# A change to a kernel

A Trainium2 kernel in raw Bass. Each change is traced through the code before it is run; then its result is given, and at the end why.

## The inputs

From the reference program:

~~~python
D_MODEL = 1024
BATCH = 1
SEQ = 256
DEPTH = 2
HEAD_DIM = 64
ROT_DIM = HEAD_DIM // 4
ROPE_THETA = 500000.0
NORM_EPS = 1e-6
Q_BLOCK = 128
D_FF = 2816
NEG_INF = -1e30
A_GROUPS = 4
A_CHUNK = 128
A_WIDTH = A_GROUPS * HEAD_DIM
B_HEADS = 12
B_KV_HEADS = 3
B_WIDTH = B_HEADS * HEAD_DIM
B_KV_WIDTH = B_KV_HEADS * HEAD_DIM
CMP_LEN = 32
CMP_STRIDE = 16
CMP_HIDDEN = 256
SLC_BLOCK = 64
SLC_TOPN = 8
WINDOW = 512
N_BRANCH = 3
FORCE_SCORE = 1e4
C_HEADS = 8
C_WIDTH = C_HEADS * HEAD_DIM
IDX_HEADS = 4
IDX_DIM = 32
IDX_ROT = IDX_DIM // 4
DSA_TOPK = 256
D_HEADS = 8
D_WIDTH = D_HEADS * HEAD_DIM
MOBA_BLOCK = 256
MOBA_TOPK = 3
EVEN_SPLITS = (2 * A_WIDTH, B_WIDTH) + (B_KV_WIDTH,) * 6 + (B_HEADS * N_BRANCH,)
ODD_SPLITS = (C_WIDTH, HEAD_DIM, HEAD_DIM, IDX_HEADS * IDX_DIM, IDX_DIM, IDX_HEADS, D_WIDTH, D_WIDTH, D_WIDTH)
EVEN_IN = sum(EVEN_SPLITS)
ODD_IN = sum(ODD_SPLITS)
MIX_OUT = A_WIDTH + B_WIDTH
N_EVEN = (DEPTH + 1) // 2
N_ODD = DEPTH // 2
RWKV_HEADS = 8
def setup_inputs(seed=0):
    out = dict(first_inputs(seed))
    for name, value in second_inputs(seed + 1).items():
        if name != "x":
            out[name + "_2"] = value
    return out
def setup_inputs(seed=0):
    import zlib
    import numpy as np
    out = dict(_drawn_inputs(seed))
    spreads = {}
    factors = {'rwkv_ln_g_2': 4.416,
     'rwkv_ln_b_2': 2.934,
     'vres_b_2': 81.53,
     'mla_q_norm_g_2': 8.0,
     'mla_kv_norm_g_2': 5.687,
     'mla_qk_norm_q_2': 8.0,
     'mla_qk_norm_k_2': 8.0,
     'gdn_norm_g_2': 3.225,
     'vres_mu_2': 8.0,
     'vres_down_2': 4.417,
     'vres_up_2': 4.374,
     'ple_norm_g_2': 2.668}
    for name, (base, spread) in spreads.items():
        noise = np.random.default_rng([zlib.crc32(name.encode()), seed]).standard_normal(out[name].shape)
        drawn = base * np.exp(spread * noise) if base else spread * noise
        out[name] = jnp.asarray(drawn.astype(out[name].dtype))
    for name, factor in factors.items():
        out[name] = (out[name] * factor).astype(out[name].dtype)
    return out
~~~

## The kernel

This version passes the check below. Parts that the changes do not touch are left out, as marked.

~~~python
from collections import namedtuple
from contextlib import ExitStack
import numpy as np
import concourse.bass as bass
from concourse import mybir
F32 = mybir.dt.float32
BF16 = mybir.dt.bfloat16
I32 = mybir.dt.int32
U32 = mybir.dt.uint32
ALU = mybir.AluOpType
ACT = mybir.ActivationFunctionType
AX = mybir.AxisListType.X
P = 128
S = 256
# ... lines 15 to 17 left out
HD = 64
# ... lines 19 to 30 left out
def constant_table():
    r = np.arange(P)
    row, col = r[:, None], r[None, :]
    parts = {}
    parts["ident"] = (row == col)
    parts["zero"] = np.zeros((P, P))
    parts["hide"] = np.where(col > row, BIG, 0.0)
    parts["incl"] = (row <= col)
    parts["strict"] = (row < col)
    parts["after"] = (row > col)
    parts["block16"] = (row // 16 == col // 16)
    parts["strict16"] = parts["block16"] & (row < col)
    parts["ident16"] = (row % 16 == r[None, :16])
    parts["level4"] = (row // 32 == col // 32) & (row // 16 % 2 == 0) & (col // 16 % 2 == 1)
    halves = lambda v: (np.ascontiguousarray(v, np.float32).view(np.uint32) >> 16).astype(np.uint16).view(np.float32)
    parts["zero_halves"] = halves(parts["zero"])
    parts["hide_halves"] = halves(parts["hide"])
# ... lines 48 to 56 stand in the diff
    parts["cmp_hide"] = np.where(end <= t, 0.0, BIG).reshape(P, -1)
    parts["cmp_any"] = (t >= 31).reshape(P, -1)
    rope = lambda theta, n: np.float32(theta) ** (-np.arange(0, n, 2, dtype=np.float32) / np.float32(n))
    parts["freq"] = np.broadcast_to(np.concatenate([rope(500000.0, 16), rope(500000.0, 8)]), (P, 12))
# ... lines 61 to 63 left out
    where, at = {}, 0
    for name, a in parts.items():
        parts[name] = np.asarray(a, np.float32).reshape(P, -1)
        where[name] = (at, parts[name].shape[1])
        at += parts[name].shape[1]
    return np.ascontiguousarray(np.concatenate(list(parts.values()), axis=1)), where
def columns(v):
    return np.asarray(v).reshape(-1, P).T
def column_table(inp):
    parts = {}
# ... lines 74 to 84 left out
        parts[name] = a.reshape(16, 2 * HD).T
    parts["sgu_b"] = np.asarray(inp["ev_sgu_b"][0]).T
    where, at = {}, 0
# ... lines 88 to 90 left out
    return np.ascontiguousarray(np.concatenate([np.asarray(a) for a in parts.values()], axis=1)), where
def row_table(inp):
    parts = {"sgu_norm": inp["ev_sgu_norm"][0], "final_norm": inp["final_norm"]}
# ... lines 94 to 97 left out
    where, at = {}, 0
# ... lines 99 to 101 left out
    return np.ascontiguousarray(np.concatenate([np.asarray(a).ravel() for a in parts.values()])[None]), where
# ... lines 103 to 105 left out
def pack_chunks(w, widths):
    out, at = [], 0
# ... lines 108 to 111 left out
    return np.concatenate(out)
# ... lines 113 to 125 left out
def even_columns():
# ... lines 127 to 129 left out
    return np.concatenate([kc, pairs[5][:HD], vc, pairs[5][HD:], a, ks, kw, pairs[:5].ravel(), vs, vw, gl])
def even_rows():
    heads = np.arange(A_WIDTH, D).reshape(2, 6, HD).transpose(1, 0, 2)
    return np.concatenate([np.arange(A_WIDTH), heads.ravel()])
def odd_columns():
    qc, kc, vc, qi, ki, wi, qd, kd, vd = (np.arange(n) + at for at, n in zip(
        (0, 512, 576, 640, 768, 800, 804, 1316, 1828), (512, 64, 64, 128, 32, 4, 512, 512, 512)))
    return np.concatenate([qi, ki, wi, kc, vc, qd, kd, qc, vd])
def merge_chunks(w_gate, branches, w_out):
# ... lines 139 to 142 left out
    return np.concatenate([np.ascontiguousarray(w).ravel() for w in out])
# ... lines 144 to 156 left out
def mixture_stream(gate, up, down, last):
    out = np.empty((len(mixture_units()) + 4, P, QUAD, BANK), np.float32)
    for at, (group, kind, i) in enumerate(mixture_units()):
        q, g = group // GROUPS, group % GROUPS
        for j in range(QUAD):
            e = q * QUAD + j
            if kind == "up":
                rows, cols = slice(i * P, (i + 1) * P), slice(g * S, (g + 1) * S)
                out[at, :, j, 0:S], out[at, :, j, S:2 * S] = gate[e, rows, cols], up[e, rows, cols]
            else:
                rows = slice(g * S + i % 2 * P, g * S + (i % 2 + 1) * P)
# ... lines 168 to 170 left out
        for half in range(2):
            out[len(mixture_units()) + 2 * c + half] = w[:, 4 * half:4 * half + 4]
    return out.reshape(-1, P, QUAD * BANK)
def lay_out(inp):
# ... lines 175 to 177 left out
    a["positions"] = np.concatenate([g["positions"].reshape(TB, P).T, g["positions_2"].reshape(TB, P).T], axis=1)
# ... lines 179 to 186 left out
    a["ffn_w"] = np.concatenate(ffn)
# ... lines 188 to 193 left out
    a["cmp_w1"] = np.concatenate([pack(g[f"ev_cmp_w1_{x}"][0]).reshape(P, -1) for x in "kv"], axis=1)
    w2k, w2v = (pack(g[f"ev_cmp_w2_{x}"][0]) for x in "kv")
    a["cmp_w2"] = np.concatenate([np.concatenate([w2k, w2k], axis=2).reshape(P, -1), w2v.reshape(P, -1)], axis=1)
    for i in range(2):
# ... lines 198 to 200 left out
        a[f"feat_w{i}"] = pack_chunks(np.concatenate(rwkv + [w[:, c[2]:c[3]]], axis=1), FEAT_CHUNKS)
        a[f"tok_w{i}"] = pack_chunks(np.concatenate([w[:, c[1]:c[2]], w[:, c[3]:c[4]], w[:, c[4]:c[5]]], axis=1), TOK_CHUNKS)
        a[f"merge_w{i}"] = merge_chunks(w[:, c[5]:c[6]], [g[f"w_br_{b}_2"][i] for b in ("rwkv", "mla", "gdn")], g["w_out_2"][i])
        a[f"lora_up{i}"] = np.concatenate([np.concatenate([g["rwkv_w_up_2"][i], g["rwkv_a_up_2"][i]], axis=0), g["rwkv_g_up_2"][i]], axis=1)
# ... lines 205 to 212 left out
    a["repeat"] = np.concatenate([np.arange(P)[:, None] == np.arange(P)[None, :] // 16 * 16 + i for i in range(1, 16)],
                                 axis=1).astype(np.float32)
    a["router"] = pack(g["moe_router_2"][0]).reshape(P, -1)
    return {k: np.ascontiguousarray(v) for k, v in a.items()}
class Program:
    def __init__(self, nc, inp, tables):
# ... lines 219 to 222 left out
        self.before = None
# ... lines 224 to 228 left out
        self.cols = sb("columns", inp["cols"].shape[1])
# ... lines 230 to 240 left out
        self.psum = self.ctx.enter_context(nc.psum_tensor("psum", [P, 8, BANK], F32))
# ... lines 242 to 247 left out
        self.ident = self.const("ident")
    def const(self, name):
        at, n = self.const_at[name]
        return self.consts[:, at:at + n]
    def col(self, name):
        at, n = self.col_at[name]
        return self.cols[:, at:at + n]
    def load(self, name, dst, src, queue=None):
# ... lines 256 to 258 left out
        (queue or self.queue).dma_start(dst, src).then_inc(loaded, 16)
        self.loads[name] = loaded, count + 16
    def load_row(self, dst, name, queue=None, group=None):
        at, n = self.row_at[name]
# ... lines 263 to 268 left out
    def solo(self, engine, steps, loads=()):
# ... lines 270 to 277 left out
        self.prog = prog
# ... lines 279 to 297 left out
        self.prog.before = self
# ... lines 299 to 307 left out
    def __init__(self, prog, at=0):
        self.prog, self.at = prog, at
# ... lines 310 to 321 left out
class Weights:
    def __init__(self, prog, pieces):
        self.prog, self.pieces = prog, pieces
        self.arrived = {}
    def buffer(self, i):
        src, at = self.pieces[i]
        return self.prog.ring[:, at:at + src.shape[1]] if isinstance(at, int) else at
# ... lines 329 to 341 left out
def chunk_weights(prog, flat, widths, places, kt=KT):
    pieces, at = [], 0
# ... lines 344 to 353 left out
    slots, sums = FFN_LAYOUTS[layout]
# ... lines 355 to 359 left out
    w.slots, w.sums, w.down = slots, sums, total + 1
    return w
def transposes(prog, sources, dst, width=P, gains=None):
# ... lines 363 to 394 left out
class Head:
    def __init__(self, prog, ph, xn, gain, scaled=True, rows=None, rstd=None):
        self.prog, self.xn, self.gain, self.scaled = prog, xn, gain, scaled
        self.rows, self.rstd = (prog.x, prog.rstd) if rows is None else (rows, rstd)
        self.piece_scaled, self.turned = ph.semaphore("piece_scaled"), ph.semaphore("turned")
        self.turned_by = [ph.semaphore("xT_by_scalar"), ph.semaphore("xT_by_vector")]
    def on_tensor(self, pe):
        prog = self.prog
        src = self.xn if self.scaled else prog.x
        for j in range(4):
            for b in range(TB):
                if self.scaled:
                    pe.wait_ge(self.piece_scaled, TB * j + b + 1)
                for i in range(2):
                    k = 2 * j + i
                    last = pe.transpose(prog.psum[:, 4 + j, i * S + b * P:i * S + (b + 1) * P],
                                        src[:, b, k * P:(k + 1) * P], prog.ident)
# ... lines 412 to 415 left out
    def on_vector(self, dve):
        prog = self.prog
        if self.scaled:
            for j in range(4):
                for b in range(TB):
                    c = slice(j * S, (j + 1) * S)
# ... lines 422 to 431 left out
        prog = self.prog
# ... lines 433 to 438 left out
class Tail:
    def __init__(self, prog, ph, junk, order=None):
        self.prog, self.junk = prog, junk
        self.order = order or [(b, n) for b in range(TB) for n in range(2)]
        self.added, self.squared = ph.semaphore("added"), ph.semaphore("squared")
        self.mean_ready, self.rooted, self.rstd_ready = (ph.semaphore(n) for n in ("mean_ready", "rooted", "rstd_ready"))
    def on_scalar(self, act):
        prog = self.prog
        act.activation(prog.warm, prog.ident[:, 0:1], ACT.Sqrt)
# ... lines 448 to 453 left out
        act.wait_ge(self.mean_ready, 1)
        act.activation(prog.mean, prog.mean, ACT.Sqrt).then_inc(self.rooted, 1)
    def on_vector(self, dve):
        prog = self.prog
        dve.wait_ge(self.squared, 2 * TB)
        dve.scalar_tensor_tensor(prog.mean, prog.ssq[:, :, 0], EPS, prog.ssq[:, :, 1], ALU.add, ALU.add)\
           .then_inc(self.mean_ready, 1)
        dve.wait_ge(self.rooted, 1)
        dve.reciprocal(prog.rstd, prog.mean).then_inc(self.rstd_ready, 1)
class TwoNorms:
    def __init__(self, prog, ph, junk, order, gain, rows):
        self.prog, self.junk, self.order, self.gain, self.rows = prog, junk, order, gain, rows
        self.added, self.squared = ph.semaphore("added"), ph.semaphore("squared")
        self.gained, self.gained_squared = ph.semaphore("gained"), ph.semaphore("gained_squared")
        self.means_ready, self.rooted, self.rstds_ready = (ph.semaphore(n) for n in ("means_ready", "rooted", "rstds_ready"))
    def on_scalar(self, act):
        prog = self.prog
        act.activation(prog.warm, prog.ident[:, 0:1], ACT.Sqrt)
# ... lines 472 to 483 left out
        act.activation(prog.two_rstds, prog.two_means, ACT.Sqrt).then_inc(self.rooted, 1)
    def gain_on_vector(self, dve, i):
        b, n = self.order[i]
        cols = slice(n * BANK, (n + 1) * BANK)
        dve.wait_ge(self.added, i + 1)
        dve.tensor_tensor(self.rows[:, b, cols], self.prog.x[:, b, cols], self.gain[:, cols], ALU.mult).then_inc(self.gained, 1)
    def means_on_vector(self, dve):
        prog = self.prog
        first, both = prog.two_means[:, 0:2], prog.two_means[:, 2:4]
# ... lines 493 to 500 left out
        dve.wait_ge(self.rooted, 1)
        dve.reciprocal(prog.two_rstds, prog.two_rstds).then_inc(self.rstds_ready, 1)
# ... lines 503 to 506 left out
        last = pe.transpose(prog.psum[:, bank, k * P:(k + 1) * P], prog.x[:, b, n * BANK + k * P:n * BANK + (k + 1) * P], prog.ident)
# ... lines 508 to 512 left out
class Exit:
    def __init__(self, prog, ph, junk, gain, banks, norm=True):
        self.prog, self.junk, self.gain, self.banks, self.norm = prog, junk, gain, banks, norm
        self.added, self.squared = ph.semaphore("added"), ph.semaphore("squared")
# ... lines 517 to 520 left out
    def on_scalar(self, act):
        prog = self.prog
        if self.norm:
            act.activation(prog.warm, prog.ident[:, 0:1], ACT.Sqrt)
# ... lines 525 to 533 left out
class Entry:
    def __init__(self, prog, ph, junk, gain, banks, blocks=LAST_ROWS, norm=True):
        self.prog, self.junk, self.gain, self.banks, self.blocks, self.norm = prog, junk, gain, banks, blocks, norm
        self.turned, self.copied = ph.semaphore("rows_turned"), ph.semaphore("rows_copied")
        self.squared, self.mean_ready, self.rooted, self.ready = (
            ph.semaphore(n) for n in ("entry_squared", "entry_mean_ready", "entry_rooted", "entry_rstd_ready"))
    def on_tensor(self, pe):
        for block, bank in zip(self.blocks, self.banks):
# ... lines 542 to 546 left out
        for i, ((b, n), bank) in enumerate(zip(self.blocks, self.banks)):
# ... lines 548 to 553 left out
    def on_scalar(self, act):
# ... lines 555 to 558 left out
        act.wait_ge(self.mean_ready, 1)
        act.activation(self.prog.mean, self.prog.mean, ACT.Sqrt).then_inc(self.rooted, 1)
    def mean_on_vector(self, dve):
        prog = self.prog
        dve.wait_ge(self.squared, len(self.blocks))
        dve.scalar_tensor_tensor(prog.mean, prog.ssq[:, :, 0], EPS, prog.ssq[:, :, 1], ALU.add, ALU.add).then_inc(self.mean_ready, 1)
    def invert_on_vector(self, dve):
        dve.wait_ge(self.rooted, 1)
        dve.reciprocal(self.prog.rstd, self.prog.mean).then_inc(self.ready, 1)
def stay_busy(prog, pe, bank, n):
    zeros = prog.const("zero").bitcast(BF16)[:, 0:P]
# ... lines 570 to 580 left out
def feed_forward(prog, weights, gain, factor=1.0, after=(), side=None, loads=None, meanwhile=None, fresh=False, exit_gain=None, then="rows", last_norm=None):
    total, psum, ring = FF_PAIRS, prog.psum, prog.ring
# ... lines 583 to 597 left out
        at = weights.slots[c % 3]
# ... lines 599 to 605 left out
    strip = lambda n: slice(32 * n, 32 * (n + 1))
    first_half, last_half = slice(0, KT // 2), slice(KT // 2, KT)
# ... lines 608 to 619 left out
    with prog.phase() as ph:
# ... lines 621 to 623 left out
        mixed, down_summed, settled = (ph.semaphore(n) for n in ("hidden_mixed", "down_summed", "settled"))
# ... lines 625 to 947 left out
class SevenProducts:
    def __init__(self, prog, ph, weights, lhsT, banks, mem, order=BLOCK_PRODUCTS):
        self.prog, self.weights, self.banks, self.order = prog, weights, banks, order
        low, high, half = slice(0, KT // 2), slice(KT // 2, KT), KT // 2
# ... lines 952 to 958 left out
        self.mixed, self.summed, self.made = (ph.semaphore(n) for n in ("rows_mixed", "weights_summed", "blocks_made"))
# ... lines 960 to 993 left out
class BlockedChunks:
    def __init__(self, prog, ph, weights, widths, z, bases, sums, mixes, temps):
        self.prog, self.weights, self.widths, self.z, self.bases, self.sums, self.temps = prog, weights, widths, z, bases, sums, temps
# ... lines 997 to 999 left out
        self.made, self.mixed, self.summed, self.p1_copied, self.posted, self.settled = (ph.semaphore(n) for n in (
# ... lines 1001 to 1007 left out
    def half(self, c):
        return self.widths[c] // 2
# ... lines 1010 to 1015 left out
        at = self.bases[c] + n * self.half(c)
# ... lines 1017 to 1067 left out
        act.activation(to, of, func, scale=self.prog.rstd[:, b:b + 1]).then_inc(self.settled, 1)
# ... lines 1069 to 1169 left out
        self.half = len(jobs[0])
# ... lines 1171 to 1177 left out
def attention(prog, groups, mem, ahead, between, plain=None):
# ... lines 1179 to 1181 left out
    least, sums = mem.take(4, 16), mem.take(4, 16)
    psum = prog.psum
# ... lines 1184 to 1192 left out
    with prog.phase() as ph:
# ... lines 1194 to 1264 left out
        def _(dve):
# ... lines 1266 to 1283 left out
            def weigh(i, g):
# ... lines 1285 to 1290 left out
                dve.reciprocal(inv, inv).then_inc(inverse, 1)
# ... lines 1292 to 1348 left out
    at, n = prog.const_at["hide_halves"]
# ... lines 1350 to 1354 left out
        per = pairs // (b + 1)
        for at in range(0, pairs, per):
# ... lines 1357 to 1364 left out
        self.prog = prog
        n1, n2 = prog.const_at["freq"][1], prog.const_at["freq2"][1]
        self.n1, self.n = n1, n1 + n2
        prog.cos = prog.rope[:, 0:TB * self.n].rearrange("p (b f) -> p b f", b=TB)
        prog.sin = prog.rope[:, TB * self.n:2 * TB * self.n].rearrange("p (b f) -> p b f", b=TB)
# ... lines 1370 to 1375 left out
        prog, pos, angle, turns, r, wrapped, n, n1 = self.prog, self.pos, self.angle, self.turns, self.r, self.wrapped, self.n, self.n1
# ... lines 1377 to 1427 left out
def heads_of(z, at, n, width=HD):
# ... lines 1429 to 1431 left out
def even_mixer(prog, w_in, w_out, w_next, exit_gain):
# ... lines 1433 to 1448 left out
    sums, hidden = mem.take(S), mem.take(2, P)
# ... lines 1450 to 1464 left out
    psum = prog.psum
    raw_pair = lambda b, p: z[:, b, Q5:Q5 + P] if p == 5 else z[:, b, Q0 + p * P:Q0 + (p + 1) * P]
    rot_pair = lambda b, p: rot[:, b, (16 if p == 5 else 6 + 2 * p) * HD:(18 if p == 5 else 8 + 2 * p) * HD]
    with prog.phase() as ph:
# ... lines 1469 to 1474 left out
        squared, mean_ready, rooted, scaled, mixed, gated_out = (
            ph.semaphore(n) for n in ("squared", "mean_ready", "rooted", "v_scaled", "mixed", "gated_out"))
# ... lines 1477 to 1568 left out
        def _(act):
# ... lines 1570 to 1592 left out
            act.wait_ge(mean_ready, 1)
            act.activation(scale, ssq, ACT.Sqrt).then_inc(rooted, 1)
# ... lines 1595 to 1626 left out
        def _(dve):
# ... lines 1628 to 1657 left out
            dve.tensor_tensor(wT, wT, spread(prog.const("incl").unsqueeze(1), 4, P), ALU.mult).then_inc(masked, 1)
# ... lines 1659 to 1675 left out
            dve.tensor_scalar(ssq, ssq, EPS, None, ALU.add).then_inc(mean_ready, 1)
            dve.wait_ge(blocks_of.settled, 12)
            rotate_to(do, prog, heads_of(z, KPOS, 8), heads_of(rot, 0, 8), 0, 8, work, rotated, 2)
            dve.wait_ge(rooted, 1)
# ... lines 1680 to 1737 left out
        rows, n = slice(b * P, (b + 1) * P), (b + 1) * P
        half = lambda x: slice(x * HD, (x + 1) * HD)
# ... lines 1740 to 1760 left out
def odd_mixer(prog, w_in, w_out, w_next, exit_gain):
# ... lines 1762 to 1777 left out
    at = prog.const_at["zero"][0]
    hide = lambda b: prog.consts[:, at + P - b * P:at + S]
    psum = prog.psum
    starts = np.cumsum([0] + ODD_CHUNKS).tolist()
    proj = lambda c, tb: psum[:, (2 * c + tb) % 4, 0:ODD_CHUNKS[c]]
    with prog.phase() as ph:
# ... lines 1784 to 1897 left out
        def _(dve):
# ... lines 1899 to 1921 left out
            for b in range(TB):
# ... lines 1923 to 1933 left out
                src = score[:, b, 0:n]
                for r in range(TOP // 8):
                    do(dve.max(top, src))
                    do(dve.match_replace(picked[:, b, 0:n], top, src, -3e38))
                    src = picked[:, b, 0:n]
# ... lines 1939 to 1946 left out
    half = lambda x: slice(x * HD, (x + 1) * HD)
# ... lines 1948 to 1958 left out
NH8 = 8
PAIRS = NH8 // 2
# ... lines 1961 to 1968 left out
def chains(prog, layer, kept, o, merge_weights):
    r, g, psum = kept.r, kept.g, prog.psum
    at = prog.const_at["incl"][0]
# ... lines 1972 to 1983 left out
    part, half, quarter = ([in_16(x_t[:, at:at + 4]), prog.arena[:, to * BANK:(to + 1) * BANK].rearrange("p (j t) -> p j t", j=16)]
                           for at, to in ((24, 4), (28, 3), (16, 1)))
# ... lines 1986 to 2020 left out
    with prog.phase() as ph:
# ... lines 2022 to 2045 left out
        def _(pe):
            def r_scores_of(pair):
# ... lines 2048 to 2052 left out
                for w in range(2):
                    for j in range(2):
                        rows = slice(j * HD, (j + 1) * HD)
# ... lines 2056 to 2068 left out
            def g_scores_of(k):
# ... lines 2070 to 2072 left out
                for j in range(4):
                    h = 4 * s + j
                    rows = slice(h % 2 * HD, h % 2 * HD + HD)
# ... lines 2076 to 2149 left out
            def second_to_64(c):
# ... lines 2151 to 2153 left out
                for j in range(16):
                    m = 16 * c + j
                    for blk in range(2):
                        rows = slice(64 * blk + 32, 64 * blk + 64)
# ... lines 2158 to 2161 left out
                    rows = slice(32, 64)
# ... lines 2163 to 2260 left out
            for pair in range(PAIRS):
# ... lines 2262 to 2351 left out
        def _(act):
# ... lines 2353 to 2381 left out
            def take_r(name, dst, src):
                act.wait_ge(r_made, R_MADE[name])
                act.activation(dst, src, ACT.Copy).then_inc(r_copied, 1)
# ... lines 2385 to 2424 left out
        def _(pool):
            def block_rows(name, matrices, v, rows, mask):
                return pool.tensor_tensor(name[rows, matrices, :], v[rows, :, rows],
                                          spread(prog.const(mask)[rows, rows].unsqueeze(1), v.shape[1], 32), ALU.mult)
            def diagonal_blocks(c):
                pool.wait_ge(r_masked, NH8 * c + NH8)
                for rows in rows_32:
                    block_rows(blocks[c], slice(0, 8), r_scores[:, c, :, 0, 1, :], rows, "strict16").then_inc(r_blocked, 1)
                for s in range(2):
                    pool.wait_ge(g_masked, 6 * (2 * c + s + 1))
                    for rows in rows_32:
                        block_rows(blocks[c], slice(8 + 4 * s, 12 + 4 * s), g_scores[:, c, 4 * s:4 * s + 4, 1, :], rows, "strict16")\
                            .then_inc(g_blocked, 1)
            def blocks_beside(c):
                for rows in rows_32:
                    block_rows(part[c], slice(0, 8), r_scores[:, c, :, 0, 1, :], rows, "level4").then_inc(part_ready, 1)
                    block_rows(part[c], slice(8, 16), g_scores[:, c, :, 1, :], rows, "level4").then_inc(part_ready, 1)
# ... lines 2442 to 2451 left out
        def _(dve):
# ... lines 2453 to 2489 left out
            def expand(q):
# ... lines 2491 to 2497 left out
                these = slice(4 * q, 4 * q + 4)
# ... lines 2499 to 2523 left out
            for c in range(TB):
                dve.tensor_copy(xc[:, mats(c), :], spread(prog.const("ident16").unsqueeze(1), 16, BASE)).then_inc(ready[c], 1)
# ... lines 2526 to 2570 left out
            dve.tensor_copy(state[:, 1], pairs_v(psum[:, 6, 0:PAIRS * HD])).then_inc(g_state_ready, 1)
            join_64(1)
            dve.wait_ge(r_made, R_MADE["state"])
            dve.tensor_tensor(state[:, 0], pairs_v(psum[:, 2, 0:PAIRS * HD]),
                              spread(r.join_scale.unsqueeze(2), PAIRS, HD), ALU.mult).then_inc(r_state_ready, 1)
# ... lines 2576 to 2589 left out
class BranchMemory:
    def __init__(self, prog, layer):
# ... lines 2592 to 2601 left out
        mem.at = self.free_at + 16 * P
# ... lines 2603 to 2607 left out
        self.kT, self.v_mla, self.state = shared.take(NH8, S), shared.take(TB, NH8 * HD), shared.take(2, PAIRS, HD)
# ... lines 2609 to 2611 left out
        self.mix, self.xv_low, self.r_rows, self.g_rows = shared.take(4, S), shared.take(S), shared.take(S), shared.take(2 * S)
        self.junk = self.g_rows
# ... lines 2614 to 2616 left out
        ra = mem.take(PAIRS, TB, 2, P)
        self.bk_at = mem.at
        bk, self.r_tok_at = mem.take(2, PAIRS, S), mem.at
        self.r_tok, gate = tokens(3), mem.take(TB, BANK)
        self.r = Rwkv(ra, bk, self.r_tok[:, 0], self.r_tok[:, 1], self.r_tok[:, 2], gate, mem.take(TB, NH8), mem.take(PAIRS))
        shared = Arena(prog, mem.at)
        self.g_at = mem.at
        qk = mem.take(PAIRS, TB, 2, P)
# ... lines 2625 to 2635 left out
        self.middle, self.first_scale, self.mu_left = early.take(PAIRS, TB, 1), early.take(PAIRS, TB), early.take(14)
# ... lines 2637 to 2643 left out
        at = self.r_tok_at + 3 * BANK
# ... lines 2645 to 2649 left out
        ring.at = 12288
# ... lines 2651 to 2662 left out
        self.rows = mem.take(2 * BANK)
# ... lines 2664 to 2667 left out
def prepare(prog, layer, feat, tok, gain, kept, v_first, normed=None):
    NOPE, PE_W, QK = 64, 32, 96
    psum, ident, cols = prog.psum, prog.ident, prog.col
# ... lines 2671 to 2679 left out
    mu, mu_left = cols(f"rwkv_mu_2{layer}"), kept.mu_left
    w = cols(f"gdn_conv_w_2{layer}")
# ... lines 2682 to 2689 stand in the diff
    LOG = float(np.exp(-0.5))
    ROOTS = dict(z=1, r=2, qk=3, g=4)
    SQUARES = dict(kk=1, z0=3, z1=5, gq=6, gk=7, q=8, k=9)
    TURNED = dict(v=0, b=2, k=3, gv=4, gk=6)
    with prog.phase() as ph:
        head = Head(prog, ph, kept.xn, gain) if normed is None else Head(prog, ph, kept.xn, gain, rows=normed, rstd=prog.two_rstds[:, 2:4])
        rows_normed = ph.semaphore("rows_normed")
        slot_full, scaled, shifted, conv_step, conv_done, z_copied = (ph.semaphore(n) for n in (
# ... lines 2698 to 2702 left out
        kk_made, kk_scaled, squared, rows_made, rows_spread, mean_ready, rooted, inverted = (ph.semaphore(n) for n in (
            "kk_made", "kk_scaled", "squared", "rows_made", "rows_spread", "mean_ready", "rooted", "inverted"))
# ... lines 2705 to 2730 left out
        def _(pe):
# ... lines 2732 to 2761 left out
            def turn(bank, src):
                for i in range(PAIRS):
                    last = pe.transpose(psum[:, bank, i * P:(i + 1) * P], src(i), ident)
                last.then_inc(blocks_turned, 1)
            def up(b):
                t = slice(b * P, (b + 1) * P)
# ... lines 2768 to 2773 left out
                    last = pe.matmul(psum[:, 4 + n, :], kept.cT[:, 2, t], kept.w_kv[:, n * BANK:(n + 1) * BANK],
                                     start=True, stop=True)
# ... lines 2776 to 2786 stand in the diff
            features(1, 1, 0)
            prog.wait_load(pe, f"lora{layer}")
# ... lines 2789 to 2816 left out
            if layer:
                pe.wait_ge(low_copied, 1)
                for i in range(4):
                    last = pe.matmul(psum[:, 4 + i // 2, i % 2 * S:(i % 2 + 1) * S], kept.vres_up[0:32, i * P:(i + 1) * P],
                                     kept.xv_low[0:32], start=True, stop=True)
# ... lines 2822 to 2828 stand in the diff
            pe.wait_ge(z_scaled, 4)
            for i in range(3):
# ... lines 2831 to 2836 left out
            pe.wait_ge(products_ready, 1)
            pe.wait_ge(kk_scaled, 2)
# ... lines 2839 to 2845 stand in the diff
            pe.wait_ge(shifted, 14)
            if layer:
# ... lines 2848 to 2872 left out
            for c in range(TB):
                pe.matmul(psum[:, 5, c * NH8:(c + 1) * NH8], prog.const("incl"), g.g[:, c, :], start=True, stop=True)
                last = pe.matmul(psum[:, 5, (TB + c) * NH8:(TB + c + 1) * NH8], prog.const("after"), g.g[:, c, :],
                                 start=True, stop=True)
            last.then_inc(sums_made, 1)
# ... lines 2878 to 2888 stand in the diff
            for b in range(TB):
                turn(4 + b, lambda i: conv[:, 8 + i, b * P:(b + 1) * P])
            turn(6, lambda i: g.qk[:, i, 0, 1, :])
            def turn_heads(n, bank):
                src = q_mla if n < 4 else k_mla
                for j in range(4):
                    last = pe.transpose(psum[0:QK, bank, j * P:(j + 1) * P], src[:, j % 2, 2 * (n % 4) + j // 2, :], ident)
# ... lines 2896 to 2914 left out
        def _(act):
# ... lines 2916 to 2979 left out
                copy(kept.xv_low[0:32], psum[0:32, 6, 0:S]).then_inc(low_copied, 1)
            act.wait_ge(mean_ready, ROOTS["z"])
# ... lines 2982 to 2988 stand in the diff
                    act.activation(kept.mix[:, i, :], psum[:, 4 + i // 2, i % 2 * S:(i % 2 + 1) * S], ACT.Sigmoid,
                                   bias=cols("vres_b_2")[:, i:i + 1]).then_inc(mix_taken, 1)
# ... lines 2991 to 3033 left out
            act.wait_ge(mean_ready, ROOTS["qk"])
            act.activation(kept.qk_stat, kept.qk_stat, ACT.Sqrt).then_inc(rooted, 1)
# ... lines 3036 to 3038 left out
            copy(kept.decayed.rearrange("p b h -> p (b h)"), psum[:, 5, 0:TB * NH8]).then_inc(sums_taken, 1)
            act.activation(g.grown.rearrange("p b h -> p (b h)"), psum[:, 5, 0:TB * NH8], ACT.Exp, scale=-1.0).then_inc(sums_taken, 1)
# ... lines 3041 to 3047 stand in the diff
                act.wait_ge(slot_full, 16 + b)
# ... lines 3049 to 3056 left out
        def _(pool):
# ... lines 3058 to 3086 left out
            pool.wait_ge(inverted, ROOTS["qk"])
# ... lines 3088 to 3100 left out
        def _(dve):
            do = Steps(dve, ph.semaphore("vector_step"))
            tt, stt, ts = dve.tensor_tensor, dve.scalar_tensor_tensor, dve.tensor_scalar
# ... lines 3104 to 3119 left out
            ts(mu_left, mu, -1.0, 1.0, ALU.mult, ALU.add).then_inc(mu_ready, 1)
# ... lines 3121 to 3127 left out
            for i in range(PAIRS):
                for c in range(TB):
                    t = slice(c * P, (c + 1) * P)
                    do(dve.tensor_tensor_scan(run[:, i, t], prog.const("ones"), decay[:, i, t], 0.0, ALU.mult, ALU.add))
            m = chunks(run)
            do(ts(kept.middle, m[:, :, :, P // 2 - 1:P // 2], -1.0, None, ALU.mult))
# ... lines 3134 to 3136 left out
            tt(m, m, spread(kept.middle, PAIRS, TB, P), ALU.add).then_inc(run_ready, 1)
            dve.wait_ge(squared, SQUARES["z1"])
            ts(kept.z_stat, kept.z_stat, EPS, None, ALU.add).then_inc(mean_ready, 1)
# ... lines 3140 to 3143 left out
            do2(ts(kept.sp, kept.pos, -1.0, None, ALU.mult))
            do2(tt(kept.sp, kept.sp, kept.pos, ALU.max))
            do2(ts(kept.pos, kept.pos, 0.0, None, ALU.max))
            do(stt(r.bk[:, 1], rate, 1.0, t4(cols(f"rwkv_k_a_2{layer}")), ALU.subtract, ALU.mult))
# ... lines 3148 to 3154 stand in the diff
            dve.wait_ge(inverted, ROOTS["z"])
            for b in range(TB):
# ... lines 3157 to 3163 stand in the diff
            for x in range(2):
                tt(kk[:, 2 * x:2 * x + 2, :], kk[:, 2 * x:2 * x + 2, :], psum[:, 6 + x, :].rearrange("p (j t) -> p j t", t=S),
# ... lines 3166 to 3209 left out
            ts(kept.qk_stat, kept.qk_stat, 1.0 / QK, EPS, ALU.mult, ALU.add).then_inc(mean_ready, 1)
            dve.wait_ge(rooted, ROOTS["qk"])
            dve.reciprocal(kept.qk_stat, kept.qk_stat).then_inc(inverted, 1)
            prog.wait_load(dve, f"branch_rows{layer}")
            dve.wait_ge(inverted, ROOTS["qk"])
# ... lines 3215 to 3224 stand in the diff
            do(tt(w1, x1, sin, ALU.mult), tt(w2, x2, sin, ALU.mult))
            do(tt(x1, x1, cos, ALU.mult), tt(x2, x2, cos, ALU.mult))
            do(tt(x1, x1, w2, ALU.subtract))
            tt(x2, x2, w1, ALU.add).then_inc(q_done, 1)
            dve.wait_ge(rows_spread, 2)
# ... lines 3230 to 3232 left out
            dve.wait_ge(rows_spread, 3)
# ... lines 3234 to 3244 left out
        self.prog, self.at = prog, 0
# ... lines 3246 to 3261 left out
        flat, pieces, at = prog.inp[f"merge_w{layer}"], [], 0
# ... lines 3263 to 3267 left out
def join_branches(prog, layer, kept, o, weights, small_loads, next_pieces, exit_gain=None):
    r, g, psum, ident = kept.r, kept.g, prog.psum, prog.ident
# ... lines 3270 to 3272 left out
    oT = Arena(prog, kept.free_at).take(3, PAIRS, S)
    t_sb, pT_sb = Arena(prog, kept.g_at).take(2, 2 * BANK), Arena(prog, kept.kept_at).take(2, 2 * BANK)
    state_at = kept.qT_at - 2 * PAIRS * HD
# ... lines 3276 to 3283 left out
    row = lambda n: spread(kept.rows[:, n * BANK:(n + 1) * BANK].unsqueeze(1), TB, BANK)
# ... lines 3285 to 3292 left out
    tiles = [(j, x, b) for j in range(2) for x in range(3) for b in range(TB)]
# ... lines 3294 to 3297 left out
    columns = FIRST_ROWS + LAST_ROWS
    adds_before = np.cumsum([0] + [x > 0 for j, x, b in tiles]).tolist()
    with prog.phase() as ph:
# ... lines 3301 to 3303 left out
        summed, centred, head_squared, head_mean, head_rooted, inverted, r_step, g_step, bonus_ready = (ph.semaphore(n) for n in (
            "summed", "centred", "head_squared", "head_mean", "head_rooted", "inverted", "r_step", "g_step", "bonus_ready"))
# ... lines 3306 to 3472 left out
        def _(act):
# ... lines 3474 to 3509 left out
            act.activation(stat, stat, ACT.Sqrt).then_inc(head_rooted, 1)
# ... lines 3511 to 3520 left out
        def _(pool):
# ... lines 3522 to 3529 left out
            pool.wait_ge(inverted, 1)
# ... lines 3531 to 3534 left out
        def _(dve):
# ... lines 3536 to 3550 left out
            def back(i):
# ... lines 3552 to 3554 left out
                dve.reciprocal(inv, inv).then_inc(inverse, 1)
# ... lines 3556 to 3601 left out
            dve.reciprocal(stat, stat).then_inc(inverted, 1)
            dve.wait_ge(inverted, 1)
# ... lines 3604 to 3606 left out
            dve.tensor_tensor(r_y, r_y, row(0), ALU.mult).then_inc(r_step, 1)
            dve.wait_ge(r_step, 2)
            dve.tensor_tensor(r_y, r_y, row(1), ALU.add).then_inc(r_step, 1)
# ... lines 3610 to 3636 left out
class Mixture:
    def __init__(self, prog, stream, gain, side):
        self.prog, self.stream, self.gain, self.side = prog, stream, gain, side
# ... lines 3640 to 3642 left out
        at = SLOT_AT[i % UNIT_SLOTS]
# ... lines 3644 to 3656 left out
    def run(self):
        prog, stream, gain, side, mem, router, slot = (
            self.prog, self.stream, self.gain, self.side, self.mem, self.router, self.slot)
        psum = prog.psum
# ... lines 3661 to 3663 left out
        W = QUAD * BLOCK * ROUNDS
        parts = mem.take(3 * TB * D // 2).bitcast(BF16).rearrange("p (m b d) -> p m b d", m=3, b=TB)
# ... lines 3666 to 3669 left out
        most, more = mem.take(1), mem.take(2)
        table_f, table = mem.take(MAX_PASSES + 1), mem.take(MAX_PASSES + 1).bitcast(I32)
        pick = mem.take(TB * W).bitcast(BF16).rearrange("p (b q w) -> p b q w", b=TB, q=2)
# ... lines 3673 to 3678 left out
        numbers = prog.const("iota")[:, 0:NE]
# ... lines 3680 to 3682 left out
        part = lambda j: slice(BLOCK * j, BLOCK * (j + 1))
# ... lines 3684 to 3704 left out
        with prog.phase() as ph:
# ... lines 3706 to 3746 left out
            def _(pe):
# ... lines 3748 to 3750 left out
                def gather(k, q):
                    for i in range(KT):
# ... lines 3753 to 3756 left out
                        for m in range(3):
                            for b in range(TB):
                                if q == 0 and i == 0 and m == 2:
                                    pe.wait_ge(low_ready, b + 1)
                                last = pe.matmul(psum[:, i, 0:W], parts[:, m, b, i * P:(i + 1) * P], pick[:, b, q, :],
# ... lines 3762 to 3852 left out
                pe.matmul(psum[:, 2, NE:3 * NE], prog.const("ones"), both, start=True, stop=False, skip_group_check=True)
                pe.matmul(psum[:, 2, NE:2 * NE], prog.const("strict"), taken[:, 1, :], start=False, stop=True, skip_group_check=True)
                pe.matmul(psum[:, 2, 2 * NE:3 * NE], prog.const("ones"), taken[:, 1, :], start=False, stop=True, skip_group_check=True)
                pe.matmul(psum[:, 2, 0:NE], prog.const("strict"), taken[:, 0, :], start=False, stop=True, skip_group_check=True)\
# ... lines 3857 to 4099 left out
class Embedding:
    def __init__(self, prog, layer):
        self.prog, self.layer, self.loaded = prog, layer, False
    def load_first(self, queue, mem):
        prog, layer = self.prog, self.layer
# ... lines 4105 to 4116 left out
        self.made, self.taken, self.summed, self.mean_ready, self.rooted, self.inverted, self.scaled = (
            ph.semaphore(n) for n in ("e_made", "e_taken", "e_summed", "e_mean_ready", "e_rooted", "e_inverted", "e_scaled"))
    def on_tensor(self, pe, b, bank, reused=True):
# ... lines 4120 to 4148 left out
        at = self.e[:, i // 2, i % 2 * BANK:(i % 2 + 1) * BANK]
# ... lines 4150 to 4154 left out
        act.activation(self.squares, at, ACT.Square, scale=float(D ** -0.5),
                       accum_out=self.ssq[:, i // 2, i % 2:i % 2 + 1]).then_inc(self.summed, 1)
    def mean_on_vector(self, dve):
        dve.wait_ge(self.summed, 2 * TB)
        dve.scalar_tensor_tensor(self.scale, self.ssq[:, :, 0], EPS, self.ssq[:, :, 1], ALU.add, ALU.add).then_inc(self.mean_ready, 1)
    def root(self, act):
        act.wait_ge(self.mean_ready, 1)
        act.activation(self.scale, self.scale, ACT.Sqrt).then_inc(self.rooted, 1)
    def invert_on_vector(self, dve):
        dve.wait_ge(self.rooted, 1)
        dve.reciprocal(self.scale, self.scale).then_inc(self.inverted, 1)
    def scale_on_pool(self, pool):
        self.prog.wait_load(pool, f"ple_norm_g_2{self.layer}")
        pool.wait_ge(self.inverted, 1)
# ... lines 4169 to 4175 left out
        prog, e = self.prog, self.e
# ... lines 4177 to 4342 left out
~~~

## The check

Each version is built for the chip and then run in the instruction-level simulator with its race detector on. The run must end, and the outputs must be finite and agree with the reference within bounds. A version can fail by a data race, a semaphore race, a deadlock, NaN or inf, wrong values, a read of memory that it has not written, or a refusal by the build. The simulator fills memory that was never written with NaN and refuses most reads of bytes that still belong to an earlier tile. The race detector takes semaphore waits and drains, with what follows from them, as order. Queue order serves between TensorE's matmuls and transposes, except in the row-tile case below; on another engine it does not order a compute instruction's write after an earlier compute instruction's read, whatever the distance. It also counts as data races, when nothing orders them, two engines on one PSUM bank and 32-partition quadrant, reads included; two matmuls from different row tiles of one tiling mode into one bank and quadrant; and two Pool instructions in which different Q7 cores both read or both write the same 16 partitions, the cores being counted from each operand's start partition. A wait on an engine's compute instruction covers its earlier compute instructions. Most reads of SBUF or PSUM bytes last written under another tensor's name are refused, padding included.

## Change 1, to the kernel above

~~~diff
--- before.py
+++ after.py
@@ -48,9 +48,8 @@
     parts["ident_halves"] = halves(parts["ident"])
     ident32 = np.ascontiguousarray(row % 32 == r[None, :32], np.float32).view(np.uint32)
     parts["ident32_halves"] = ((ident32[:, 1::2] & 0xffff0000) | (ident32[:, 0::2] >> 16)).view(np.float32)
-    parts["pick8"] = np.concatenate([r[None, :8] == 2 * i + row // HD for i in range(4)], axis=1)
-    parts["spread8"] = np.concatenate([(row == 2 * i + col // HD) for i in range(4)], axis=1)
-    parts["head_pick"] = (row // HD == r[None, :2])
+    parts["head_pick"] = (row // HD == r[None, :32])
+    parts["head_spread"] = np.concatenate([row % HD == 32 * x + col // HD for x in range(2)], axis=1)
     n_cmp = 15
     t = (np.arange(TB)[:, None, None] * P + r[None, :, None]).transpose(1, 0, 2)
     end = np.arange(n_cmp)[None, None, :] * 16 + 31
@@ -2682,8 +2681,9 @@
     t4 = lambda c, n=4: spread(c.unsqueeze(2), n, S)
     chunks = lambda x: x.rearrange("p i (c t) -> p i c t", c=TB)
     two_banks = lambda bank: psum[:, bank:bank + 2, :].rearrange("p b (j t) -> p (b j) t", t=S)
-    pick = lambda i: prog.const("pick8")[:, i * NH8:(i + 1) * NH8]
-    spread8 = lambda i: prog.const("spread8")[0:NH8, i * P:(i + 1) * P]
+    strip = lambda i: slice(32 * i, 32 * (i + 1))
+    half = lambda i: slice(HD * i, HD * (i + 1))
+    head_pick, head_spread = prog.const("head_pick"), prog.const("head_spread").rearrange("p (x n) -> p x n", x=2)
     q_mla, k_mla, qk_squares = kept.q_mla, kept.k_mla, kept.qk_squares
     rope_shape = [TB, NH8, PE_W // 2]
     cos, sin = (spread(t[:, :, 12:28].unsqueeze(2), *rope_shape) for t in (prog.cos, prog.sin))
@@ -2776,11 +2776,13 @@
                 last.then_inc(kv_made, 1)
             def sums_of(src, bank, at):
                 for i in range(PAIRS):
-                    last = pe.matmul(psum[0:NH8, bank, at:at + S], pick(i), src[:, i, :], start=(i == 0), stop=(i == PAIRS - 1))
+                    last = pe.matmul(psum[strip(i), bank, at:at + S], head_pick, src[:, i, :], start=True, stop=True)
                 return last
             def spread_rows(rows, bank):
-                for i in range(PAIRS):
-                    last = pe.matmul(psum[:, bank + i // 2, i % 2 * S:(i % 2 + 1) * S], spread8(i), rows, start=True, stop=True)
+                for x in range(2):
+                    for n in range(2):
+                        last = pe.matmul(psum[:, bank + n, x * S:(x + 1) * S], head_spread[half(n), x, :], rows[half(n)],
+                                         start=True, stop=True)
                 return last
             head.on_tensor(pe)
             features(0, 0, 0)
@@ -2822,7 +2824,7 @@
                 last.then_inc(mix_made, 1)
             features(6, 2, 2)
             pe.wait_ge(inverted, ROOTS["r"])
-            spread_rows(kept.r_rows[0:NH8], 6).then_inc(rows_spread, 1)
+            spread_rows(kept.r_rows, 6).then_inc(rows_spread, 1)
             features(7, 3, 0)
             if layer:
                 pe.wait_ge(mix_taken, 4)
@@ -2839,7 +2841,7 @@
             for b in range(TB):
                 for i in range(PAIRS):
                     last = pe.matmul(psum[:, 6, b * NH8 + 2 * i:b * NH8 + 2 * i + 2], products[:, i, b * P:(b + 1) * P],
-                                     prog.const("head_pick"), start=True, stop=True)
+                                     head_pick[:, 0:2], start=True, stop=True)
             last.then_inc(bonus_made, 1)
             features(10, 4, 2)
             pe.wait_ge(zT_copied, 3)
@@ -2878,11 +2880,11 @@
             tokens(15, 1, 0)
             pe.wait_ge(inverted, ROOTS["g"])
             pe.wait_ge(turned_copied, TURNED["k"] + 1)
-            spread_rows(kept.g_rows[0:NH8, 0:S], 6).then_inc(rows_spread, 1)
+            spread_rows(kept.g_rows[:, 0:S], 6).then_inc(rows_spread, 1)
             tokens(16, 1, 1, range(0, 4))
             pe.wait_ge(sums_taken, 3)
             pe.wait_ge(inverted, ROOTS["g"] + 1)
-            spread_rows(kept.g_rows[0:NH8, S:2 * S], 4).then_inc(rows_spread, 1)
+            spread_rows(kept.g_rows[:, S:2 * S], 4).then_inc(rows_spread, 1)
             tokens(16, 1, 1, range(4, KT))
             pe.wait_ge(silu_done, 3)
             pe.wait_ge(unit_done, 2)
@@ -2982,7 +2984,7 @@
             act.activation(kept.z_stat, kept.z_stat, ACT.Sqrt).then_inc(rooted, 1)
             mixed(5)
             act.wait_ge(mean_ready, ROOTS["r"])
-            act.activation(kept.r_rows[0:NH8], kept.r_rows[0:NH8], ACT.Sqrt).then_inc(rooted, 1)
+            act.activation(kept.r_rows, kept.r_rows, ACT.Sqrt).then_inc(rooted, 1)
             if layer:
                 act.wait_ge(mix_made, 1)
                 for i in range(4):
@@ -3041,7 +3043,7 @@
             act.activation(g.left.rearrange("p b h -> p (b h)"), psum[:, 5, TB * NH8:2 * TB * NH8], ACT.Exp, scale=-1.0)\
                .then_inc(sums_taken, 1)
             act.wait_ge(mean_ready, ROOTS["g"])
-            act.activation(kept.g_rows[0:NH8], kept.g_rows[0:NH8], ACT.Sqrt).then_inc(rooted, 1)
+            act.activation(kept.g_rows, kept.g_rows, ACT.Sqrt).then_inc(rooted, 1)
             act.wait_ge(conv_done, 12)
             act.activation(conv[:, 8:12], conv[:, 8:12], ACT.Silu).then_inc(silu_done, 1)
             for b in range(TB):
@@ -3148,7 +3150,7 @@
             dve.wait_ge(kk_made, 1)
             stt(k, r.bk[:, 1], 1.0, k, ALU.add, ALU.mult).then_inc(k_ready, 1)
             dve.wait_ge(rows_made, 1)
-            ts(kept.r_rows[0:NH8], psum[0:NH8, 7, 0:S], 1e-12, None, ALU.add).then_inc(mean_ready, 1)
+            ts(kept.r_rows, psum[:, 7, 0:S], 1e-12, None, ALU.add).then_inc(mean_ready, 1)
             shift(5)
             dve.wait_ge(rooted, ROOTS["z"])
             dve.reciprocal(kept.z_stat, kept.z_stat).then_inc(inverted, 1)
@@ -3157,7 +3159,7 @@
                 for x, (at, n) in enumerate(((0, 256), (256, P))):
                     ts(z[:, b, at:at + n], z[:, b, at:at + n], kept.z_stat[:, x, b:b + 1], None, ALU.mult).then_inc(z_scaled, 1)
             dve.wait_ge(rooted, ROOTS["r"])
-            dve.reciprocal(kept.r_rows[0:NH8], kept.r_rows[0:NH8]).then_inc(inverted, 1)
+            dve.reciprocal(kept.r_rows, kept.r_rows).then_inc(inverted, 1)
             shift(6)
             dve.wait_ge(rows_spread, 1)
             dve.wait_ge(squared, SQUARES["kk"])
@@ -3215,10 +3217,10 @@
             do(tt(q_mla, q_mla, spread(kept.qk_stat[:, 0].unsqueeze(3), TB, NH8, QK), ALU.mult))
             convolve(14)
             dve.wait_ge(rows_made, 2)
-            ts(kept.g_rows[0:NH8], psum[0:NH8, 4, :], 1e-12, None, ALU.add).then_inc(mean_ready, 1)
+            ts(kept.g_rows, psum[:, 4, :], 1e-12, None, ALU.add).then_inc(mean_ready, 1)
             dve.wait_ge(rooted, ROOTS["g"])
             for x in range(2):
-                dve.reciprocal(kept.g_rows[0:NH8, x * S:(x + 1) * S], kept.g_rows[0:NH8, x * S:(x + 1) * S]).then_inc(inverted, 1)
+                dve.reciprocal(kept.g_rows[:, x * S:(x + 1) * S], kept.g_rows[:, x * S:(x + 1) * S]).then_inc(inverted, 1)
             do(tt(q_mla, q_mla, spread(kept.gain_q.unsqueeze(1).unsqueeze(1), TB, NH8, QK), ALU.mult))
             x1, x2 = q_mla[:, :, :, NOPE:NOPE + 16], q_mla[:, :, :, NOPE + 16:QK]
             w1, w2 = kept.q_work
~~~

### Trace

1. The diff, hunk by hunk.
 - `constant_table`: `pick8` (32 columns) and `spread8` (512) go; `head_pick` grows from 2 to 32 columns; `head_spread` is new, 256 columns.
 - `prepare` helpers: `pick` and `spread8` go; `strip`, `half`, `head_pick`, `head_spread` come.
 - `sums_of`: four accumulating matmuls into PSUM partitions 0:8 become four separate ones into 32-partition strips. `spread_rows`: four matmuls with K=8 become four with K=64.
 - Three `spread_rows` calls pass all partitions of `r_rows` or `g_rows`; the bonus matmul slices `head_pick[:, 0:2]`.
 - Scalar: both Sqrt activations cover 128 partitions. Vector: both `ts` reads of banks 7 and 4, and the three reciprocals, cover 128 partitions. No semaphore count is altered.

2. Constants. `row // HD` is 0 or 1, so `row // HD == r[None, :32]` is [128, 32]: column 0 picks rows 0–63, column 1 rows 64–127, and columns 2–31 are zero. `row % HD == 32 * x + col // HD` broadcasts to [128, 128] for each x, and the pair concatenates to [128, 256]. `rearrange("p (x n) -> p x n", x=2)` gives n=128. The table shrinks from 546 columns to 288 in these entries, so space falls. The offsets come from `where`, and "zero" stays next to "hide" because both stand earlier. The table loader concatenates `parts`, so the new bytes arrive under the constants tensor.

3. Do the sums land right? For pair i, `psum[strip(i), bank, at:at + S]` gets row 32i+h = sum over 64 channels of head 2i+h, for h=0,1. At i=0 rows 0 and 1 hold heads 0 and 1; at i=2 rows 64 and 65 hold heads 4 and 5; at i=3 rows 96 and 97 hold heads 6 and 7. Rows 32i+2 to 32i+31 are exactly zero. The four strips write all 128 partitions, so `psum[:, 7, 0:S]` has no unwritten byte. For g, `psum[:, 4, :]` spans 512 columns; both halves were needed by the old read too, and each call now fills all four quadrants of its half.

4. Does `start=True` on every strip destroy a sibling? The Trainium skill's PSUM page says the first-matmul flag clears bits, not data, over the bank and the quadrants written. Each strip is its own quadrant and no chain remains open, so the second g half clears bits of finished sums only. The data survive.

5. Are the strip outputs legal? The output partition starts are 0, 32, 64, 96 with M=32, K=128. The TensorE page allows column tiles at these starts. Four column tiles may share a bank in disjoint quadrants; they are one row tile, so the row-tile rule does not bite.

6. Does the spread read the right rows? For n and x, lhsT is `head_spread[half(n), x, :]`, [64, 128], and rhs is `rows[half(n)]`, [64, 256]; both start at partition 0 or 64. Output partition m takes the row with row % 64 = 32x + m // 64, that is row 64n + 32x + m // 64 = 32(2n+x) + m // 64. That is pair i = 2n+x, head m // 64. It is written to `bank + n`, columns x*S. The old code put pair i in `bank + i // 2` at `i % 2 * S`. Trips: (x,n) = (0,0) gives pair 0, (0,1) pair 2, (1,0) pair 1, (1,1) pair 3. Each matches.

7. Row tiles. n=0 uses array rows 0–63 and n=1 rows 64–127, and they run back to back. Could both hit one bank and quadrant? n=0 writes only `bank`, n=1 only `bank + 1`; for r that is 6 and 7, for g 6 and 7, then 4 and 5. Both matmuls into one bank come from the same row tile. The loop order alternates tiles but never crosses banks. Earlier users of those banks are separated from the spread by a wait on `inverted`: for r, bank 7 was read by the vector `ts` before `mean_ready`, then rooted and inverted. The neighbours `features(6, 2, 2)`, `features(7, 3, 0)` and the `tokens` calls have their bodies left out.

8. Do the zero rows make NaN or inf? Zero plus 1e-12, rooted, is about 1e-6, and its reciprocal about 1e6: finite. In the spread those rows meet weight 0, giving 0. Every row read by a K=64 matmul was written, since `ts`, Sqrt and reciprocal all cover 128 partitions; the g reciprocals cover columns 0:256 and 256:512.

9. Order of the wider SBUF accesses. `ts` on r writes and increments `mean_ready`; the scalar engine waits `ROOTS["r"]`=2, roots in place and increments `rooted`; the vector engine waits `rooted` 2, inverts and increments `inverted`; TensorE waits `ROOTS["r"]`. For g the same at 4, with two reciprocals and waits at 4 and 5. The chain is whole and its counts are unmoved, as only the last matmul of each helper carries an increment.

10. The new partitions 8–127: who else holds these bytes? `self.junk = self.g_rows`, and the rows are taken as `shared.take(S)` and `shared.take(2 * S)`, so the bytes are reserved on all partitions. A full-height junk write also touches partitions 0–7, so the ordering that the old g write needed covers the rest. A conflict would need a neighbour living only in partitions 8–127 of those columns; no printed line shows one.

11. The new PSUM quadrants 1–3 of banks 7 and 4: could an engine still be reading them? Printed users of these banks, such as `turn(4 + b, ...)`, the `kv` products and `two_banks`, cover quadrant 0 as well, so waits that protected the old 0:8 access cover these. The preceding waits at the `sums_of` calls are left out.

12. Names. `pick8` and `spread8` have no remaining printed use. The only printed old use of two-column `head_pick` is sliced to 2 columns, so its bonus output keeps 2 columns. `half` and `strip` are locals of `prepare`; no printed line there rebinds them. A use in left-out lines cannot be judged.

13. Weighing. Values, finiteness, legality and semaphore counts all close. The riskiest new access is the pair of K=64 row tiles in `spread_rows`; `psum[:, bank + n, ...]` closes it by giving each row tile its own bank. The remaining risk lies in left-out neighbours of the wider rows and quadrants. The forecast is that this version passes.

Verdict before the run: it passes the check (chance of passing: 87 in 100).

### Result

The version passed the check. It also gave the right result on a Trainium2 chip.

## Why change 1 passed

A near version failed with a data race:

~~~text
PsumBankConflict: PSUM bank conflict (core 0): PE WRITE(psum) and the earlier PE WRITE(psum) both use PSUM bank 6, partitions 0-31, and nothing orders them: the earlier instruction is PE instruction #2657 and engine PE is only synchronized with PE instructions through #2640. PSUM collision: two Tensor Engine matmuls from different row tiles (stationary operands at SBUF partitions 0 and 32, tiling mode 32x128) write the same PSUM bank quadrant (partitions 0-127 and 0-127) without ordering. The PE array runs different row tiles of one tiling mode concurrently; on trn2 this is NRT error 1004 (PSUM_COLLISION) at 4 or more fp32 columns per matmul and silently wrong sums at 1-2 columns.
[cut]
~~~

From that version to this one:

~~~diff
--- before.py
+++ after.py
@@ -50,5 +50,5 @@
     parts["ident32_halves"] = ((ident32[:, 1::2] & 0xffff0000) | (ident32[:, 0::2] >> 16)).view(np.float32)
     parts["head_pick"] = (row // HD == r[None, :32])
-    parts["head_spread"] = (row % 32 == col // HD)
+    parts["head_spread"] = np.concatenate([row % HD == 32 * x + col // HD for x in range(2)], axis=1)
     n_cmp = 15
     t = (np.arange(TB)[:, None, None] * P + r[None, :, None]).transpose(1, 0, 2)
@@ -2683,5 +2683,6 @@
     two_banks = lambda bank: psum[:, bank:bank + 2, :].rearrange("p b (j t) -> p (b j) t", t=S)
     strip = lambda i: slice(32 * i, 32 * (i + 1))
-    head_pick, head_spread = prog.const("head_pick"), prog.const("head_spread")
+    half = lambda i: slice(HD * i, HD * (i + 1))
+    head_pick, head_spread = prog.const("head_pick"), prog.const("head_spread").rearrange("p (x n) -> p x n", x=2)
     q_mla, k_mla, qk_squares = kept.q_mla, kept.k_mla, kept.qk_squares
     rope_shape = [TB, NH8, PE_W // 2]
@@ -2779,7 +2780,8 @@
                 return last
             def spread_rows(rows, bank):
-                for i in (0, 2, 1, 3):
-                    last = pe.matmul(psum[:, bank + i // 2, i % 2 * S:(i % 2 + 1) * S], head_spread[strip(i)], rows[strip(i)],
-                                     start=True, stop=True)
+                for x in range(2):
+                    for n in range(2):
+                        last = pe.matmul(psum[:, bank + n, x * S:(x + 1) * S], head_spread[half(n), x, :], rows[half(n)],
+                                         start=True, stop=True)
                 return last
             head.on_tensor(pe)
~~~

The place most open to breaking is `spread_rows`, which now takes its operands from partitions above 0 and so runs on different row tiles. Here `head_spread[half(n), x, :]` and `rows[half(n)]` start at partition 0 for n=0 and 64 for n=1, and the output is `psum[:, bank + n, x * S:(x + 1) * S]`. Each row tile therefore owns one bank: both matmuls into `bank` come from partitions 0–63, both into `bank + 1` from 64–127.

The near version looped `for i in (0, 2, 1, 3)` over `head_spread[strip(i)]`, with output `bank + i // 2`. Strips 0 and 1, starting at partitions 0 and 32, both wrote the first bank; strips 2 and 3 both wrote the next. The message names exactly the first pair: bank 6, "stationary operands at SBUF partitions 0 and 32, tiling mode 32x128". Bank 6 is the first bank of the r call and of the first g call, and the r call comes first.

The rule, in the message and on the Trainium skill's PSUM page, is that different row tiles of one tiling mode may not write one bank and quadrant unordered. The values survive because `head_spread` places its one at row 32x + m // 64 within the half, so K=64 still selects row 32(2n+x) + m // 64.

The trace in hindsight. Step 7 decided it: two row tiles, one bank each. Step 6 fixed the row mapping and step 8 the zero rows, which stay finite at about 1e6.

In step 12 the words "no printed line there rebinds them" hold on the print, though `prepare` is not printed in full.

Steps 7, 10, 11 and 12 leaned on left-out lines: the bodies of `features` and `tokens`, holders of the wider SBUF rows, waits before `sums_of`, and other uses of the names. The simulator pass settles these for the check, and the correct chip result agrees.

To carry over. When a change moves matmul operands to other start partitions, list the row tile and PSUM bank of each matmul in issue order, and check that no two row tiles of one mode write the same bank and quadrant without order between them.
